# A change to a kernel

A Trainium2 kernel in raw Bass for eight cores. Each change is traced through the code before it is run; then its result is given, and at the end why.

## The inputs

From the reference program:

~~~python
D_MODEL = 1024
BATCH = 1
SEQ = 2048
DEPTH = 2
DEC_BATCH = 8
DEC_SEQ = 8
PAST_LEN = 8192
PAGE_SIZE = 128
SB_HEADS = 8
SB_HEAD_DIM = 64
SB_WIDTH = SB_HEADS * SB_HEAD_DIM
SB_BLOCK = 128
SB_BIAS_INIT = -6.0
GDN_HEADS = 4
GDN_DK = 128
GDN_DV = 128
GDN_QK_WIDTH = GDN_HEADS * GDN_DK
GDN_V_WIDTH = GDN_HEADS * GDN_DV
GDN_QKV_WIDTH = 2 * GDN_QK_WIDTH + GDN_V_WIDTH
GDN_CONV = 4
GDN_CHUNK = 64
SC_WIDTH = D_MODEL
SC_CONV = 3
AB_IN_COLS = 4 * SB_WIDTH + GDN_QKV_WIDTH + GDN_V_WIDTH + 2 * GDN_HEADS
AB_MIX_WIDTH = SB_WIDTH + GDN_V_WIDTH
L_AB = (DEPTH + 1) // 2
L_C = DEPTH // 2
NORM_EPS = 1e-6
kernel_name = "stickbreak_gdn_shortconv_hybrid_step"
_drawn_inputs = setup_inputs
def setup_inputs(seed: int = 0) -> dict:
    key = jax.random.key(seed)
    ks = jax.random.split(key, 24)
    f32 = jnp.float32
    n_pages = PAST_LEN // PAGE_SIZE
    n_used = DEC_BATCH * n_pages
    n_pool = n_used + max(1, n_used // 4)
    page_table = jax.random.permutation(ks[0], n_pool)[:n_used].reshape(DEC_BATCH, n_pages).astype(jnp.int32)
    dt = jnp.exp(jax.random.uniform(ks[1], (L_AB, GDN_HEADS), f32, np.log(1e-3), np.log(1e-1)))
    return {
        "x_prompt": jax.random.normal(ks[2], (BATCH, SEQ, D_MODEL), f32),
        "x_sample": jax.random.normal(ks[3], (DEC_BATCH, DEC_SEQ, D_MODEL), f32),
        "cache_sb_k": jax.random.normal(ks[4], (L_AB, n_pool, PAGE_SIZE, SB_HEADS, SB_HEAD_DIM), f32),
        "cache_sb_v": jax.random.normal(ks[5], (L_AB, n_pool, PAGE_SIZE, SB_HEADS, SB_HEAD_DIM), f32),
        "state_gdn": jax.random.normal(ks[6], (L_AB, DEC_BATCH, GDN_HEADS, GDN_DK, GDN_DV), f32) * GDN_DK ** -0.5,
        "state_gdn_conv": jax.random.normal(ks[7], (L_AB, DEC_BATCH, GDN_CONV - 1, GDN_QKV_WIDTH), f32),
        "state_sconv": jax.random.normal(ks[8], (L_C, DEC_BATCH, SC_CONV - 1, SC_WIDTH), f32),
        "page_table": page_table,
        "norm_w": 1.0 + 0.02 * jax.random.normal(ks[9], (DEPTH, D_MODEL), f32),
        "ab_w_in": jax.random.normal(ks[10], (L_AB, D_MODEL, AB_IN_COLS), f32) * D_MODEL ** -0.5,
        "ab_sb_bias": SB_BIAS_INIT + 0.5 * jax.random.normal(ks[19], (L_AB, SB_HEADS), f32),
        "ab_conv_w": jax.random.normal(ks[11], (L_AB, GDN_CONV, GDN_QKV_WIDTH), f32) * GDN_CONV ** -0.5,
        "ab_a_log": jnp.log(jax.random.uniform(ks[12], (L_AB, GDN_HEADS), f32, 1.0, 16.0)),
        "ab_dt_bias": dt + jnp.log(-jnp.expm1(-dt)),
        "ab_out_norm_w": 1.0 + 0.02 * jax.random.normal(ks[13], (L_AB, GDN_DV), f32),
        "ab_w_out": jax.random.normal(ks[14], (L_AB, AB_MIX_WIDTH, D_MODEL), f32) * AB_MIX_WIDTH ** -0.5,
        "sc_w_in": jax.random.normal(ks[15], (L_C, D_MODEL, 4 * SC_WIDTH), f32) * D_MODEL ** -0.5,
        "sc_conv_w": jax.random.normal(ks[16], (L_C, SC_CONV, SC_WIDTH), f32) * SC_CONV ** -0.5,
        "sc_w_out": jax.random.normal(ks[17], (L_C, SC_WIDTH, D_MODEL), f32) * SC_WIDTH ** -0.5,
        "final_norm_w": 1.0 + 0.02 * jax.random.normal(ks[18], (D_MODEL,), f32),
    }
def setup_inputs(seed=0):
    import zlib
    import numpy as np
    out = dict(_drawn_inputs(seed))
    spreads = {}
    factors = {'ab_sb_bias': 36.608,
     'ab_out_norm_w': 5.01,
     'final_norm_w': 8.407,
     'cache_sb_k': 8.0,
     'cache_sb_v': 8.0}
    for name, (base, spread) in spreads.items():
        noise = np.random.default_rng([zlib.crc32(name.encode()), seed]).standard_normal(out[name].shape)
        drawn = base * np.exp(spread * noise) if base else spread * noise
        out[name] = jnp.asarray(drawn.astype(out[name].dtype))
    for name, factor in factors.items():
        out[name] = (out[name] * factor).astype(out[name].dtype)
    return out
~~~

## The kernel

This version passes the check below. Parts that the changes do not touch are left out, as marked.

~~~python
from contextlib import ExitStack
import numpy as np
import concourse.bass as bass
from concourse import mybir
F32 = mybir.dt.float32
F32R = mybir.dt.float32r
I32 = mybir.dt.int32
ACT = mybir.ActivationFunctionType
ALU = mybir.AluOpType
P = 128
D = 1024
KC = D // P
NCORE = 8
SEQ = 2048
OWN = SEQ // NCORE
TS = 8
HALO = 8
T = SEQ + TS
WIN0 = SEQ - OWN - HALO
WQ = OWN + HALO
WIN = WQ + TS
EPS = 1e-6
SBH, SBD = 8, 64
SBW = SBH * SBD
GH = 4
PAGE = 128
NPAGE = 64
BA = 2 * GH
VB = SBW + BA
GDN_TAPS, SC_TAPS = 4, 3
GW = 412
# ... lines 32 to 34 left out
class Stage:
    def __init__(self, nc, name):
        self.nc, self.name, self.ctx, self.sems = nc, name, ExitStack(), []
# ... lines 38 to 43 left out
    def sb(self, name, shape, dt=F32):
        return self.ctx.enter_context(self.nc.sbuf_tensor(f"{self.name}_{name}", shape, dt))
    def psum(self, name, shape):
        return self.ctx.enter_context(self.nc.psum_tensor(f"{self.name}_{name}", shape, F32))
    def sem(self, name):
        self.sems.append(self.nc.alloc_semaphore(f"{self.name}_{name}"))
        return self.sems[-1]
    def block(self):
# ... lines 52 to 54 left out
def rows_and_split(nc, name, src, w_dram, w_rows_dram, xh, xl, rstd, raw, dst, stored, next_w):
    NX, NB, NRAW = 2, 4, 4
# ... lines 57 to 60 left out
    W = widths[-1]
# ... lines 62 to 65 left out
    with Stage(nc, name) as st:
        x = st.sb("x", [P, NX, KC, W])
        sq = st.sb("sq", [P, KC, W])
        total = st.sb("total", [P, 2, W])
# ... lines 70 to 76 stand in the diff
        acc = st.psum("acc", [P, NB, 512])
        w_in, const_set = st.sem("w_in"), st.sem("const_set")
        x_in = [st.sem(f"x_in{b}") for b in range(NX)]
        raw_in = [st.sem(f"raw_in{b}") for b in range(NRAW)]
        w_rounded, reduced = st.sem("w_rounded"), st.sem("reduced")
        w_split = [st.sem(f"w_split_{s}") for s in ("dve", "pool")]
        squared, row_summed, row_logs, row_set = (st.sem(s) for s in ("squared", "row_summed", "row_logs", "row_set"))
        summed, logged, factor_set = st.sem("summed"), st.sem("logged"), st.sem("factor_set")
        rounded, split_off = st.sem("rounded"), st.sem("split_off")
# ... lines 86 to 92 stand in the diff
                if n >= NX:
                    sp.wait_ge(split_off, (n - NX + 1) * KC)
                    sp.wait_ge(squared, n - NX + 1)
                sp.dma_start(x[:, n % NX, :, 0:widths[n]], by_chunk(src)[:, :, groups[n]]).then_inc(x_in[n % NX], 16)
            def load_weights(c):
                if c >= NRAW:
                    sp.wait_ge(*is_split(c - NRAW))
                sp.dma_start(raws[c % NRAW], w_rows_dram[:, c]).then_inc(raw_in[c % NRAW], 16)
# ... lines 101 to 122 left out
        def subtract_weights(eng, c):
            eng.wait_ge(w_rounded, c + 1)
            eng.tensor_tensor(lo[:, c], raws[c % NRAW], hi[:, c].bitcast(F32), ALU.subtract).then_inc(w_split[c % 2], 1)
        @block.gpsimd
        def _(pool):
            def reduce(n):
                pool.wait_ge(squared, n + 1)
                if n >= 2:
                    pool.wait_ge(summed, n - 1)
                for half in (4, 2):
                    pool.tensor_tensor(sq[:, 0:half, 0:widths[n]], sq[:, 0:half, 0:widths[n]],
                                       sq[:, half:2 * half, 0:widths[n]], ALU.add)
                    pool.drain()
                pool.tensor_tensor(total[:, n % 2, 0:widths[n]], sq[:, 0, 0:widths[n]], sq[:, 1, 0:widths[n]], ALU.add
                                   ).then_inc(reduced, 1)
            subtract_weights(pool, 1)
            subtract_weights(pool, 3)
            reduce(0)
            subtract_weights(pool, 5)
            subtract_weights(pool, 7)
            for n in range(1, NG):
                reduce(n)
# ... lines 145 to 150 left out
        def _(act):
# ... lines 152 to 171 left out
            def row(b):
# ... lines 173 to 202 left out
        def _(pe):
            pe.wait_ge(const_set, 2)
            def sums(n):
                pe.wait_ge(reduced, n + 1)
                b = batch_of[n]
                at = groups[n].start - groups[batches[b][0]].start
# ... lines 209 to 238 left out
        def _(dve):
            dve.memset(eps[:], EPS).then_inc(const_set, 1)
            dve.memset(mean[:], 1.0 / D).then_inc(const_set, 1)
            def subtract_x(n):
                for c in range(KC):
                    dve.wait_ge(rounded, n * KC + c + 1)
                    dve.scalar_tensor_tensor(xl[:, c, groups[n]], x[:, n % NX, c, 0:widths[n]], w[:, c:c + 1],
                                             xh[:, c, groups[n]].bitcast(F32), ALU.mult, ALU.subtract).then_inc(split_off, 1)
            dve.wait_ge(w_in, 16)
            subtract_x(0)
            subtract_weights(dve, 0)
            subtract_weights(dve, 2)
            subtract_x(1)
            subtract_weights(dve, 4)
            subtract_weights(dve, 6)
            for j in range(NJ):
                if j + 2 < NG:
                    subtract_x(j + 2)
                o, i = out_ready(dve, j, 1)
                dve.wait_ge(factor_set, j + 1)
                dve.tensor_scalar(o, i, factor[:, j:j + 1], None, ALU.mult).then_inc(dve_out, 1)
                if j == NG - 4:
                    next_w.subtract(dve, 0)
# ... lines 262 to 267 left out
        mm = pe.matmul(out, w_lo(c), x_hi(c), start=False, stop=(n == KC - 1))
    return mm
class Weights:
    def __init__(self, nc, w_dram, raw, hi, lo, loaded, rounded, ready):
        self.nc, self.w_dram, self.raw, self.hi, self.lo = nc, w_dram, raw, hi, lo
        self.loaded, self.rounded, self.ready, self.used = loaded, rounded, ready, None
        self.raws, self.splits = len(raw), len(hi)
    @classmethod
    def of_stage(cls, st, w_dram, raws, splits, used):
        raw = st.sb("w_raw", [P, raws, KC, P])
        hi, lo = (st.sb(s, [P, splits, KC, P], F32R) for s in ("w_hi", "w_lo"))
        tiles = lambda t: [t[:, n] for n in range(t.shape[1])]
        w = cls(st.nc, w_dram, tiles(raw), tiles(hi), tiles(lo), [st.sem(f"w_loaded{b}") for b in range(raws)],
# ... lines 281 to 285 left out
    def load(self, sp, n):
        if n >= self.raws:
            sp.wait_ge(self.ready, n - self.raws + 1)
        sp.dma_start(self.raw[n % self.raws], self.w_dram[n]).then_inc(self.loaded[n % self.raws], 16)
    def round(self, eng, n):
        eng.wait_ge(self.loaded[n % self.raws], n // self.raws * 16 + 16)
# ... lines 292 to 294 left out
        copy(self.hi[n % self.splits], self.raw[n % self.raws]).then_inc(self.rounded, 1)
    def subtract(self, eng, n):
        eng.wait_ge(self.rounded, n + 1)
        eng.tensor_tensor(self.lo[n % self.splits], self.raw[n % self.raws],
                          self.hi[n % self.splits].bitcast(F32), ALU.subtract).then_inc(self.ready, 1)
    def product(self, pe, out, n, xh, xl, cols, x_split=None, order=range(KC)):
# ... lines 301 to 303 left out
def convolve(dve, parts, w, taps):
    for i in range(taps):
        for y, x in parts:
            v = x[:, i:i + y.shape[-1]]
            if i == 0:
                ins = dve.tensor_scalar(y, v, w[:, 0:1], None, ALU.mult)
            else:
                ins = dve.scalar_tensor_tensor(y, v, w[:, i:i + 1], y, ALU.mult, ALU.add)
        if i < taps - 1:
# ... lines 313 to 319 stand in the diff
    wide = lambda n: len(blocks[n][1]) > 1
    kind = lambda n: blocks[n][2]
# ... lines 322 to 324 left out
    nth = lambda of, n: of.index(n) + 1
# ... lines 326 to 332 left out
    def sums_behind(n, m):
        if n - 2 not in normed:
            return []
        count, last = len(blocks[n - 2][1]), len(blocks[n][1]) - 1
        return [g for g in range(count) if min(g + 1, last) == m]
    with Stage(nc, name) as st:
# ... lines 339 to 341 left out
            w.add_split(*(st.sb(f"{s}{n}", [P, KC, P], F32R)[:] for s in ("w_hi", "w_lo")))
# ... lines 343 to 349 stand in the diff
        acc = st.psum("acc", [P, NB, 512])
        ss = st.psum("ss", [P, 2, 512])
        const_set, par_in = st.sem("const_set"), st.sem("par_in")
# ... lines 353 to 359 stand in the diff
        def buffer(n):
            at = same(n).index(n)
            b, of = (y_wide, wide_stored) if wide(n) else (y_short, short_stored)
            return b[:, at % len(of), 0:width[n]], of[at % len(of)], at // len(of) * 16
        @block.sync
        def _(sp):
            def store(n):
# ... lines 367 to 372 stand in the diff
                if n + AHEAD < NBLK:
                    w.load(sp, n + AHEAD)
                if 1 <= n <= NBLK:
                    if kind(n - 1) == "plain":
                        sp.wait_ge(copied, first_item[n])
                        store(n - 1)
                    elif kind(n - 1) != "qk":
                        sp.wait_ge(activated, nth(silu, n - 1))
                        store(n - 1)
                if n - 3 in normed:
                    sp.wait_ge(scaled, sums_before[n - 3] + len(blocks[n - 3][1]))
                    store(n - 3)
            sp.wait_ge(tail_out, len(conv))
            sp.dma_start(tail_dram, tail[:]).then_inc(tail_stored, 16)
            sp.wait_ge(tail_stored, 16)
            for n in range(NBLK):
# ... lines 389 to 394 stand in the diff
            def sum_of(n, m):
                k, g = sums_before[n] + m, parts(n)[m]
                pe.wait_ge(squared, k + 1)
                if k >= 2:
                    pe.wait_ge(logs, k - 1)
                pe.matmul(ss[:, k % 2, 0:g.stop - g.start], ones[:], sq[:, k % 2, 0:g.stop - g.start],
                          start=True, stop=True).then_inc(summed, 1)
            for n in range(NBLK):
                pe.wait_ge(w.ready, n + 1)
                for k in range(first_item[n], first_item[n + 1]):
                    if k >= NB:
                        pe.wait_ge(copied, k - NB + 1)
                    g = items[k][1]
                    w.product(pe, acc[:, k % NB, 0:g.stop - g.start], n, xh, xl, g).then_inc(product, 1)
                    for m in sums_behind(n, k - first_item[n]):
                        sum_of(n - 2, m)
        @block.scalar
        def _(act):
            act.wait_ge(const_set, 2)
            def square(n, m):
# ... lines 415 to 421 stand in the diff
                for m, g in enumerate(parts(n)):
# ... lines 423 to 435 stand in the diff
                if n - 2 in normed:
                    roots(n - 2)
                if n + AHEAD < NBLK:
                    w.round(act, n + AHEAD)
                if n in silu:
                    y, _, _ = buffer(n)
                    if n in conv:
                        act.wait_ge(convolved, nth(conv, n))
                    else:
                        act.wait_ge(copied, first_item[n + 1])
                    nc.scalar.activation(y, y, ACT.Silu).then_inc(activated, 1)
                if n in normed:
                    act.wait_ge(activated, nth(silu, n))
                    for m in range(min(2, len(parts(n)))):
                        square(n, m)
        @block.vector
        def _(dve):
            dve.memset(ones[:], 1.0).then_inc(const_set, 1)
            dve.memset(eps[:], EPS).then_inc(const_set, 1)
# ... lines 455 to 462 left out
            def copy(n, k, to):
                g = items[k][1]
                at = g.start - cols[n].start
                dve.wait_ge(product, k + 1)
                dve.tensor_tensor(to[:, at:at + g.stop - g.start], acc[:, k % NB, 0:g.stop - g.start], rstd[:, g], ALU.mult
                                  ).then_inc(copied, 1)
            def scale_behind(n, m):
                for at in sums_behind(n, m):
                    y, _, _ = buffer(n - 2)
                    k, g = sums_before[n - 2] + at, parts(n - 2)[at]
                    dve.wait_ge(root_set, k + 1)
                    dve.scalar_tensor_tensor(y[:, g], y[:, g], blocks[n - 2][5], root[:, k % 2, 0:g.stop - g.start],
                                             ALU.mult, ALU.mult).then_inc(scaled, 1)
            for n in range(NBLK):
                ks = range(first_item[n], first_item[n + 1])
                y, _, _ = buffer(n)
# ... lines 479 to 485 left out
                else:
                    i = blocks[n][4]
                    prompt, taps = width[n] - TS, par[:, i, H:]
                    early = parts(n)[-1].start
# ... lines 490 to 494 left out
                    if early:
                        dve.drain()
                        convolve(dve, [(y[:, 0:early], x[:, 0:H + early])], taps, GDN_TAPS)
                    copy(n, ks[-1], x[:, H:])
                    dve.drain()
                    dve.tensor_copy(xs[:, H:], x[:, H + prompt:H + prompt + TS])
                    dve.drain()
                    dve.tensor_copy(tail[:, i, 0:H], x[:, prompt:prompt + H])
                    dve.tensor_copy(tail[:, i, H:], xs[:, TS:]).then_inc(tail_out, 1)
                    convolve(dve, [(y[:, early:prompt], x[:, early:H + prompt]), (y[:, prompt:prompt + TS], xs)],
                             taps, GDN_TAPS).then_inc(convolved, 1)
                    dve.drain()
                    scale_behind(n, len(ks) - 1)
                    if n + AHEAD < NBLK:
                        w.subtract(dve, n + AHEAD)
def constants():
# ... lines 511 to 531 stand in the diff
    NB = NFULL + 1
    PART = 4
    N = NPAIR * NB
    STEPS = [(i, b) for g in range(0, NPAIR, 2) for b in reversed(range(NB)) for i in (g, g + 1)]
    with Stage(nc, name) as st:
        q_raw, q = (st.sb(s, [P, NPAIR, WQ]) for s in ("q_raw", "q"))
# ... lines 538 to 555 stand in the diff
        totals, plus, carried, weights = (st.sem(s) for s in ("totals", "plus", "carried", "weights"))
        used, gated, stored = st.sem("used"), st.sem("gated"), st.sem("stored")
        block = st.block()
        FIRST = NFULL - PART
        SPLIT = 113
        def where(s):
            i, b = STEPS[s]
            at = b * KB - WIN0
# ... lines 564 to 566 left out
        def load_keys(eng, i, late):
            rows = slice(i * P, (i + 1) * P)
            if late:
                eng.dma_start(k[:, i, NFULL, 1:REST + 1], k_dram[rows, NFULL * KB:SEQ - 1]).then_inc(k_in[i][0], 16)
            blocks = slice(FIRST, NFULL) if late else slice(0, FIRST)
            eng.dma_start(k[:, i, blocks, 1:], k_dram[rows, blocks.start * KB:blocks.stop * KB].rearrange("d (b k) -> d b k", k=KB)
                          ).then_inc(k_in[i][int(not late)], 16)
        def load_values(eng, i, late):
            cols = slice(i * P, (i + 1) * P)
            rows = lambda b, n: bass.AP(vb_dram.tensor, (b * KB - 1) * VB + cols.start, [[VB, P], [KB * VB, n], [1, P]])
            if late:
                eng.dma_start(v[0:REST + 1, i, NFULL], vb_dram[NFULL * KB - 1:SEQ - 1, cols]).then_inc(v_in[i][0], 16)
                eng.dma_start(v[:, i, FIRST:NFULL], rows(FIRST, PART)).then_inc(v_in[i][0], 16)
                return
            eng.dma_start(v[:, i, 1:FIRST], rows(1, FIRST - 1)).then_inc(v_in[i][1], 16)
            for at, to in ((1, SPLIT), (SPLIT, P)):
                eng.dma_start(v[at:to, i, 0], vb_dram[at - 1:to - 1, cols]).then_inc(v_in[i][1], 16)
        @block.sync
# ... lines 585 to 597 stand in the diff
                sync.dma_start(gate[:, i], win_dram[(Z0 + i) * P:(Z0 + i + 1) * P, 0:WQ]).then_inc(gate_in[i], 16)
            for late in (True, False):
                for i in range(2, NPAIR):
                    load_keys(sync, i, late)
                    load_values(sync, i, late)
# ... lines 603 to 608 stand in the diff
            pool.memset(k[:, :, :, 0:1], 0.0)
            pool.memset(total[:], 0.0)
            pool.drain()
            pool.sem_inc(zeros_set, 1)
            for g in range(0, NPAIR, 2):
                for n in range(2):
                    for i in (g, g + 1):
                        pool.wait_ge(v_in[i][n], (32, 48)[n])
# ... lines 617 to 625 stand in the diff
                pe.wait_ge(q_scaled, i + 1)
                if b == NFULL:
# ... lines 628 to 631 left out
                    pe.wait_ge(weights, s - 2)
                    pe.wait_ge(totals, totals_by(s))
# ... lines 634 to 645 stand in the diff
                    if d > c:
                        mm = pe.matmul(z[0:rows, s % 3, h, c:d], ident[0:rows, 0:rows], masked[0:rows, m:m + d - c],
                                       start=False, stop=True, skip_group_check=True)
                mm.then_inc(carried, 1)
            def apply(s):
                i, b, rows, c, _, _ = where(s)
# ... lines 652 to 670 left out
        def _(act):
            act.dma_start(q_raw[:, 1], win_dram[(Q0 + 1) * P:(Q0 + 2) * P, 0:WQ]).then_inc(q_in[1], 16)
            load_keys(act, 1, True)
            load_values(act, 1, True)
            nc.scalar.preload_act_table_set("natural_log_exp_and_others")
            def weigh(s):
                _, _, rows, c, _, _ = where(s)
                act.wait_ge(carried, s + 1)
                if s >= 3:
                    act.wait_ge(used, s - 2)
                nc.scalar.activation(a[0:rows, s % 3, :, c:], z[0:rows, s % 3, :, c:WQ], ACT.Exp).then_inc(weights, 1)
            for s in range(N + 1):
                if s < N:
                    _, _, rows, c, _, _ = where(s)
                    t_s = t[0:rows, s % 2, :, c:]
                    act.wait_ge(scores, s + 1)
                    if s >= 2:
                        act.wait_ge(plus, s - 1)
                    nc.scalar.activation(t_s, z[0:rows, s % 3, :, c:WQ], ACT.Exp).then_inc(exps, 1)
                    act.wait_ge(exps, s + 1)
                    nc.scalar.activation(t_s, t_s, ACT.Ln, bias=1.0).then_inc(logs, 1)
                if s >= 1:
# ... lines 693 to 720 stand in the diff
            def gate_pair(i):
                dve.wait_ge(used, N // 2 * (i // 2) + 2 * NB - 1 + i % 2)
                dve.wait_ge(gate_in[i], 16)
                dve.tensor_tensor(o[:, i], out[:, i % 2, 0:WQ], gate[:, i], ALU.mult).then_inc(gated, 1)
            scale(0)
            scale(1)
            dve.wait_ge(zeros_set, 1)
            for s in range(N):
                i, b, rows, c, d, m = where(s)
# ... lines 730 to 740 left out
                sp_s = sp[0:rows, s % 3, :, c:]
                dve.wait_ge(logs, s + 1)
                if s >= 3:
# ... lines 744 to 749 stand in the diff
                                      .to_broadcast([rows, 2, d - c]), ALU.mult)
                    dve.drain()
# ... lines 752 to 757 left out
def head_constants():
    r = np.arange(2 * SBH * TS)[:, None]
    half, head, query = r // 32 % 2, r % 32 // TS, r % TS
# ... lines 761 to 763 left out
    return np.repeat(np.arange(P, dtype=np.int32)[:, None], NPAGE, 1)
BLK = 32
PER = P // BLK
HALF = P // 2
def gdn_and_pages(nc, name, kv_dram, q_dram, vb_dram, win_dram, rate_dram, out_w_dram, consts, same_block_dram, state_dram,
# ... lines 769 to 773 left out
    ALL = NCH + 1
    FIRST_OUT = WIN0 // P
    GROUP = P // (H * PER)
    NGROUP = NCH // GROUP
# ... lines 778 to 782 left out
    before = lambda j, n=1: ORDER[ORDER.index(j) - n] if ORDER.index(j) >= n else None
    out_before = lambda j: outs[outs.index(j) - 1] if outs.index(j) else None
    NP = 4
    NX = NPAGE // NP
# ... lines 787 to 790 left out
    W = NP * HQ
    HALF_Q, VH = HQ // 2, SBW // 2
# ... lines 793 to 836 left out
    blocks, solved, solved_t = (nc.dram_tensor(f"{name}_{s}", (NGROUP * P, BLK * BLK), F32, kind="Internal").ap()
# ... lines 838 to 840 left out
    def block_rows(m, j, d):
        rows = m[j * H * PER:(j + 1) * H * PER].rearrange("(h d) (i c) -> d i h c", d=PER, c=BLK)
# ... lines 843 to 846 left out
    with Stage(nc, name) as st:
# ... lines 848 to 854 left out
        beta, g, tmp, log_beta, minus_gc, gc, gcb, k_scale, to_last, eg_last = (st.sb(s, [P, ALL, H]) for s in (
            "beta", "g", "tmp", "log_beta", "minus_gc", "gc", "gcb", "k_scale", "to_last", "eg_last"))
        ss, rstd = (st.sb(s, [P, H]) for s in ("ss", "rstd"))
        ones, eps = st.sb("ones", [P, P]), st.sb("eps", [P, 1])
        ident_r = st.sb("ident_r", [P, P], F32R)
        from_here, later = (next_w.hi[0][:, n * KC // 2:(n + 1) * KC // 2] for n in range(2))
# ... lines 861 to 870 left out
        ev, vb, kd = mat("ev"), mat("vb"), mat("kd")
# ... lines 872 to 874 left out
        pages, row = (st.sb(s, [P, NPAGE], I32) for s in ("pages", "row"))
        index = pages
# ... lines 877 to 881 left out
        bias = st.sb("bias", [1, SBH])
        bias_rows = st.sb("bias_rows", [P, 1])
# ... lines 884 to 896 left out
        const_in, ba_in, state_in, const_set = (st.sem(s) for s in ("const_in", "ba_in", "state_in", "const_set"))
        zeros_set, zeros_y_set, cleared = st.sem("zeros_set"), st.sem("zeros_y_set"), st.sem("cleared")
# ... lines 899 to 909 left out
        table_in, proj_in, bias_in, late_in = (st.sem(s) for s in ("table_in", "proj_in", "bias_in", "late_in"))
# ... lines 911 to 915 left out
        absolute, shrunk, logs = st.sem("absolute"), st.sem("shrunk"), st.sem("logs")
        plus, summed, carried, weights, used = (st.sem(s) for s in ("plus", "summed", "carried", "weights", "used"))
        masked_out, head_picked, page_done = st.sem("masked_out"), st.sem("head_picked"), st.sem("page_done")
        block = st.block()
# ... lines 920 to 1037 left out
        def _(pool):
            def gather(x):
                if x >= NX:
                    return
                b = x % NBUF
                if x >= NBUF:
                    pool.wait_ge(used, x - NBUF + 1)
                for p in range(NP):
                    at = index[:, x * NP + p:x * NP + p + 1]
                    pool.indirect_dma_start(kvp[b][:, p], None, pool_dram, bass.IndirectOffsetOnAxis(ap=at, axis=0)
                                            ).then_inc(page_in[b], 16)
            pool.memset(kv[:, 4], 0.0).then_inc(zeros_set, 1)
            pool.wait_ge(indexed, 1)
            gather(0)
            for s in (y_s[:], y2[:], yt32[:], y[:], yt64[:], r32[:]):
                pool.memset(s, 0.0)
            pool.drain()
            pool.memset(r64[:], 0.0).then_inc(zeros_y_set, 1)
            for x in range(1, NBUF):
                gather(x)
            for step, j in STEPS:
                if step == "page_apply":
                    gather(j + NBUF)
# ... lines 1061 to 1399 left out
            dve.tensor_copy(ident_r[:], consts["ident"][:])
            dve.tensor_copy(from_here, four(consts["from_here"][:]))
            dve.tensor_copy(later, four(consts["later"][:]))
# ... lines 1403 to 1425 left out
                dve.tensor_scalar(s[:, NCH], s[:, NCH], consts["upto"][:, TS - 1:TS], None, ALU.mult)
# ... lines 1427 to 1446 left out
            dve.tensor_copy(mask_new[:].rearrange("k (n q) -> k n q", q=TS), each_head(consts["not_earlier"][0:TS, 0:TS]))
# ... lines 1448 to 1573 left out
def finish(nc, name, mix_dram, gate, w, x_dram, par_dram, norm1_dram, norm2_dram, y_dram, tail_dram,
# ... lines 1575 to 1577 left out
    NB = 6
    OUT0, SC, OUT1, NW = 0, KC, 5 * KC, 6 * KC
    AHEAD = 2
    with Stage(nc, name) as st:
# ... lines 1582 to 1586 left out
        mix = st.sb("mix", [P, KC - GH, WIN])
        h0, h1, h2, xn, sq = (full(s) for s in ("h0", "h1", "h2", "xn", "sq"))
        mix_hi, mix_lo, xn_hi, xn_lo, y_hi, y_lo = (full(s, F32R) for s in (
            "mix_hi", "mix_lo", "xn_hi", "xn_lo", "y_hi", "y_lo"))
        rstd = st.sb("rstd", [P, 2, WIN])
# ... lines 1592 to 1599 left out
        ss = st.psum("ss", [P, 2, 512])
        const_set, params_in, mix_in, h0_in = (st.sem(s) for s in ("const_set", "params_in", "mix_in", "h0_in"))
        mix_rounded, mix_split = st.sem("mix_rounded"), st.sem("mix_split")
        added, squared, summed, rstd_log, rstd_set = (st.sem(s) for s in (
            "added", "squared", "summed", "rstd_log", "rstd_set"))
        scaled, xn_rounded, xn_split = st.sem("scaled"), st.sem("xn_rounded"), st.sem("xn_split")
        u_out, gb_out, gz_out, cu_out = (st.sem(s) for s in ("u_out", "gb_out", "gz_out", "cu_out"))
        gated, y_rounded, y_split, tail_out = (st.sem(s) for s in ("gated", "y_rounded", "y_split", "tail_out"))
        block = st.block()
# ... lines 1609 to 1619 left out
        def _(sp):
            sp.dma_start(mix[:], by_chunk(mix_dram[0:SBW])).then_inc(mix_in, 16)
            sp.dma_start(h0[:], by_chunk(x_dram)).then_inc(h0_in, 16)
            sp.dma_start(par[:], par_dram).then_inc(params_in, 16)
            sp.dma_start(norm_w[:, 0], norm1_dram).then_inc(params_in, 16)
            sp.dma_start(norm_w[:, 1], norm2_dram).then_inc(params_in, 16)
            for n in range(w.raws, NW):
                w.load(sp, n)
            sp.wait_ge(tail_out, KC)
            sp.dma_start(tail_dram, tail[:]).then_inc(stored, 16)
            for c in range(KC):
                sp.wait_ge(scaled, KC + c + 1)
                sp.dma_start(y_dram[c * P:(c + 1) * P], xn[:, c]).then_inc(stored, 16)
            sp.wait_ge(stored, 16 * (1 + KC))
            sp.wait_ge(states_stored, 32)
        @block.tensor
        def _(pe):
            pe.wait_ge(const_set, 1)
            def multiply(n, hi, lo, split=None):
                pe.wait_ge(w.ready, n + 1)
                if n >= NB:
                    pe.wait_ge(*bank_free(n - NB))
                w.product(pe, banked(n), n, hi, lo, slice(0, WIN), split, MIX_ORDER if n < SC else range(KC)).then_inc(product, 1)
            def sums(i, c):
                pe.wait_ge(squared, i * KC + c + 1)
                pe.matmul(ss[:, i, 0:WIN], mean[:], sq[:, c], start=(c == 0), stop=(c == KC - 1)).then_inc(summed, 1)
            for i, (first, hi, lo, split) in enumerate(((OUT0, mix_hi, mix_lo, mix_split), (OUT1, y_hi, y_lo, y_split))):
                for c in range(KC):
                    multiply(first + c, hi, lo, split if c == 0 else None)
                    if c >= 2:
                        sums(i, c - 2)
                sums(i, KC - 2)
                sums(i, KC - 1)
                if i == 0:
                    for n in range(SC, OUT1):
                        multiply(n, xn_hi, xn_lo, xn_split if n == SC else None)
        @block.scalar
        def _(act):
# ... lines 1658 to 1667 left out
            def root(i):
# ... lines 1669 to 1705 left out
        def _(dve):
# ... lines 1707 to 1721 left out
            def add(i, c):
# ... lines 1723 to 1726 left out
            def scale(i):
# ... lines 1728 to 1740 left out
            for j in range(KC):
# ... lines 1742 to 1747 left out
                dve.tensor_tensor(x[:, H:], banked(n + 2), u[:, b], ALU.mult).then_inc(cu_out, 1)
# ... lines 1749 to 1752 left out
                dve.drain()
                dve.tensor_copy(tail[:, j, 0:H], x[:, WQ:WQ + H])
                dve.tensor_copy(tail[:, j, H:], xs[:, TS:]).then_inc(tail_out, 1)
# ... lines 1756 to 1758 left out
                dve.drain()
# ... lines 1760 to 1762 left out
                dve.drain()
                dve.wait_ge(gz_out, j + 1)
                dve.tensor_tensor(y_j, y_j, gz[:, b], ALU.mult).then_inc(gated, 1)
# ... lines 1766 to 1768 left out
            for c in range(KC):
                add(1, c)
            scale(1)
def hybrid_step(nc, i, o, tmp):
    vb_stored = [nc.alloc_semaphore(f"vb_stored{b}") for b in range(2)]
    pw_loaded = [nc.alloc_semaphore(f"pw_loaded{b}") for b in range(2)]
    pw_rounded, pw_ready = nc.alloc_semaphore("pw_rounded"), nc.alloc_semaphore("pw_ready")
# ... lines 1776 to 1782 stand in the diff
        raw_tiles = [raw[:, n * KC * P:(n + 1) * KC * P].rearrange("p (c n) -> p c n", c=KC) for n in range(2)]
        hi, lo = (sb(s, [P, KC, P], F32R)[:] for s in ("pw_hi0", "pw_lo0"))
        plain = lambda n: (i["w_proj"][n], CTX, "plain", o["k"][n * P:(n + 1) * P])
        window = lambda n: (i["w_proj"][SBW // P + n], OWN_WINDOW, "gate" if n >= Z0 else "plain", tmp["win"][n * P:(n + 1) * P])
        def delta(part, h):
            n = 3 * h + part
            _, groups, factor = GDN_PLAN[n]
            dst = tmp["gdn_kv"][(2 * h + part - 1) * P:(2 * h + part) * P] if part else tmp["gdn_q"][h * P:(h + 1) * P]
            return i["w_gdn"][n], groups, "v" if part == 2 else "qk", dst, n, factor
        blocks = []
        for h in range(GH):
            between = (window(Q0 + 2 * h), window(Q0 + 2 * h + 1)) if h < 2 else (window(GZ0 + 2 * h - 4), window(GZ0 + 2 * h - 3))
            blocks += [delta(1, h), between[0], plain(h), between[1], delta(2, h), delta(0, h)]
# ... lines 1796 to 1805 stand in the diff
            bufs = [sb(f"buf{n}", [P, 4 * KC * P]) for n in range(3)]
# ... lines 1807 to 1809 left out
            gdn_and_pages(nc, "gdn", tmp["gdn_kv"], tmp["gdn_q"], o["vb"], tmp["win"], i["rate"], i["out_norm_w"], consts,
                          i["join_halves"], i["state"], o["k"], i["sb_bias"], i["sb_bias_rows"], i["pages"], i["page_rows"],
# ... lines 1812 to 1814 left out
    nc.clear_and_free_semaphores([*vb_stored, *pw_loaded, pw_rounded, pw_ready, tail_stored, states_stored, y_stored, *w_loaded, w_rounded, w_ready])
# ... lines 1816 to 1824 left out
def kernel(x_prompt, x_sample, cache_sb_k, cache_sb_v, state_gdn, state_gdn_conv, state_sconv, page_table,
# ... lines 1826 to 1869 left out
    dram = lambda n, s, dt, kind: nc.dram_tensor(n, s, dt, kind=kind).ap()
    i = {n: dram(f"in_{n}", v.shape, mybir.dt.from_np(v.dtype), "ExternalInput") for n, v in maps[0].items()}
    o = {n: dram(f"out_{n}", s, F32, "ExternalOutput") for n, s in outs.items()}
    tmp = {n: dram(f"tmp_{n}", s, F32, "Internal") for n, s in temps.items()}
# ... lines 1874 to 1876 left out
    def rows(of, heads):
# ... lines 1878 to 1889 left out
    sp, ss = tails("tail_sc", list(range(KC)))
    return (y_p, y_s, k_p, v_p, k_s, v_s, c(results[-1]["new_state"][0])[None, None],
            np.stack([r["new_state"][1] for r in results])[None], gp, gs, sp, ss)
~~~

## The check

Each version is built for the chip and then run in the instruction-level simulator with its race detector on. The run must end, and the outputs must be finite and agree with the reference within bounds. A version can fail by a data race, a semaphore race, a deadlock, NaN or inf, wrong values, a read of memory that it has not written, or a refusal by the build. The simulator fills memory that was never written with NaN and refuses most reads of bytes that still belong to an earlier tile.

## Change 1, to the kernel above

~~~diff
--- before.py
+++ after.py
@@ -70,7 +70,6 @@
         w = st.sb("w", [P, KC])
         mean, eps = st.sb("mean", [P, P]), st.sb("eps", [P, 1])
         factor = st.sb("factor", [P, NJ])
-        raw_more = st.sb("raw_more", [P, VB])
         hi, lo = (st.sb(s, [P, KC, VB], F32R) for s in ("hi", "lo"))
         out = st.sb("out", [P, 2, VB])
         ss, st_ = st.psum("ss", [P, 2, 512]), st.psum("st", [P, 2, 512])
@@ -86,7 +85,7 @@
         product, act_out, dve_out = st.sem("product"), st.sem("act_out"), st.sem("dve_out")
         block = st.block()
         is_split = lambda c: (w_split[c % 2], c // 2 + 1)
-        raws = [raw[:, n * VB:(n + 1) * VB] for n in range(NRAW - 1)] + [raw_more[:]]
+        raws = [raw[:, n * VB:(n + 1) * VB] for n in range(NRAW - 1)] + [out[:, 1]]
         @block.sync
         def _(sp):
             def load_x(n):
@@ -313,7 +312,7 @@
             dve.drain()
     return ins
 GDN_PLAN = [x for h in range(GH) for x in ((h, OWN_WINDOW, P ** -0.5), (GH + h, CTX, 1.0), (2 * GH + h, CTX, None))]
-def project(nc, name, blocks, par_dram, xh, xl, rstd, w, tail_dram, tail_stored):
+def project(nc, name, blocks, par_dram, xh, xl, rstd, w, bias_dram, bias_key, ones_r, tail_dram, tail_stored):
     H = GDN_TAPS - 1
     NPAR = H + GDN_TAPS
     NBLK, NB, NS, AHEAD = len(blocks), 6, 4, 3
@@ -343,7 +342,11 @@
         x = st.sb("x", [P, H + T])
         xs = st.sb("xs", [P, H + TS])
         y_wide, y_short = st.sb("y_wide", [P, 2, T]), st.sb("y_short", [P, NS, WIN])
-        sq, root = st.sb("sq", [P, 2, GW]), st.sb("root", [P, 2, GW])
+        sq = st.sb("sq", [P, 2, GW])
+        root = sq
+        bias, bias_lo, bias_pair = (st.sb(s, [P, SBH]) for s in ("bias", "bias_lo", "bias_pair"))
+        bias_hi = st.sb("bias_hi", [P, SBH], F32R)
+        first_row = st.sb("first_row", [P, 2])
         par = st.sb("par", [P, len(conv), NPAR])
         tail = st.sb("tail", [P, len(conv), 2 * H])
         ones, eps = st.sb("ones", [P, P]), st.sb("eps", [P, 1])
@@ -353,7 +356,7 @@
         convolved, activated = st.sem("convolved"), st.sem("activated")
         squared, summed, logs = st.sem("squared"), st.sem("summed"), st.sem("logs")
         root_set, scaled = st.sem("root_set"), st.sem("scaled")
-        tail_out = st.sem("tail_out")
+        tail_out, bias_in = st.sem("tail_out"), st.sem("bias_in")
         wide_stored = [st.sem(f"wide_stored{b}") for b in range(2)]
         short_stored = [st.sem(f"short_stored{b}") for b in range(NS)]
         block = st.block()
@@ -367,6 +370,8 @@
                 y, stored, _ = buffer(n)
                 sp.dma_start(blocks[n][3], y).then_inc(stored, 16)
             sp.dma_start(par[:], par_dram).then_inc(par_in, 16)
+            for row in (0, 1, SBD, SBD + 1):
+                sp.dma_start(bias[row:row + 1], bias_dram).then_inc(bias_in, 16)
             for n in range(2, AHEAD):
                 w.load(sp, n)
             for n in range(NBLK + 4):
@@ -389,6 +394,34 @@
                 if n not in [m for m in range(NBLK) for l in same(m) if l > m and buffer(l)[1] is buffer(m)[1]]:
                     _, stored, before = buffer(n)
                     sp.wait_ge(stored, before + 16)
+        @block.gpsimd
+        def _(pool):
+            pool.memset(bias_key[:].bitcast(F32), 0.0)
+            pool.memset(ones_r[:].bitcast(F32), 1.0)
+            pool.memset(first_row[:], 0.0)
+            pool.drain()
+            for at in (0, SBD):
+                pool.memset(first_row[at:at + 1, 0:1], 1.0)
+            pool.drain()
+            pool.tensor_scalar(first_row[:, 1:2], first_row[:, 0:1], -1.0, 1.0, ALU.mult, ALU.add)
+            pool.drain()
+            pool.wait_ge(const_set, 2)
+            pool.wait_ge(bias_in, 64)
+            for at in (0, SBD):
+                r = slice(at, at + 2)
+                pool.tensor_copy(bias_hi[r], bias[r])
+                pool.drain()
+                pool.tensor_tensor(bias_lo[r], bias[r], bias_hi[r].bitcast(F32), ALU.subtract)
+                pool.drain()
+                pool.tensor_scalar(bias_lo[r], bias_lo[r], first_row[r, 1:2], None, ALU.mult)
+                pool.tensor_scalar(bias_pair[r], bias_hi[r].bitcast(F32), first_row[r, 0:1], None, ALU.mult)
+                pool.drain()
+                pool.tensor_tensor(bias_pair[r], bias_pair[r], bias_lo[r], ALU.add)
+                pool.drain()
+                for i in range(SBH // 2):
+                    h = 2 * i + at // SBD
+                    pool.tensor_scalar(bias_key[r, i, 1:], ones[r, 0:P - 1], bias_pair[r, h:h + 1], None, ALU.mult)
+            pool.drain()
         @block.tensor
         def _(pe):
             pe.wait_ge(const_set, 2)
@@ -415,7 +448,7 @@
                 k, g = sums_before[n] + m, parts(n)[m]
                 y, _, _ = buffer(n)
                 if k >= 2:
-                    act.wait_ge(summed, k - 1)
+                    act.wait_ge(scaled, k - 1)
                 nc.scalar.activation(sq[:, k % 2, 0:g.stop - g.start], y[:, g], ACT.Square).then_inc(squared, 1)
             def roots(n):
                 nc.scalar.preload_act_table_set("natural_log_exp_and_others")
@@ -423,13 +456,11 @@
                     k = sums_before[n] + m
                     r = root[:, k % 2, 0:g.stop - g.start]
                     act.wait_ge(summed, k + 1)
-                    if k >= 2:
-                        act.wait_ge(scaled, k - 1)
                     nc.scalar.activation(r, ss[:, k % 2, 0:g.stop - g.start], ACT.Ln, bias=eps[:, 0:1]).then_inc(logs, 1)
+                    act.wait_ge(logs, k + 1)
+                    nc.scalar.activation(r, r, ACT.Exp, scale=-0.5).then_inc(root_set, 1)
                     if m + 2 < len(parts(n)):
                         square(n, m + 2)
-                    act.wait_ge(logs, k + 1)
-                    nc.scalar.activation(r, r, ACT.Exp, scale=-0.5).then_inc(root_set, 1)
             for n in range(1, AHEAD):
                 w.round(act, n)
             for n in range(NBLK):
@@ -511,21 +542,21 @@
     k, q = np.arange(P)[:, None], np.arange(P)[None, :]
     mats = dict(
         ident=k == q,
-        suffix=-1.0 * (k >= q),
         suffix0=-1.0 * ((k >= q) | (k == 0)),
         earlier=k < q,
         not_earlier=-1e30 * (k >= q),
+        suffix=-1.0 * (k >= q),
         upto=k <= q,
         later=-1e30 * (k > q),
         from_here=1e30 * (q >= k),
     )
     assert list(mats) == CONST
     return np.stack([m.astype(np.float32) for m in mats.values()], 1)
-CONST = ["ident", "suffix", "suffix0", "earlier", "not_earlier", "upto", "later", "from_here"]
+CONST = ["ident", "suffix0", "earlier", "not_earlier", "suffix", "upto", "later", "from_here"]
 def join_halves():
     k, c = np.arange(P)[:, None], np.arange(P // 2)[None, :]
     return -1.0 * (k // 32 == 1 - c // 32).astype(np.float32)
-def prompt_attention(nc, name, k_dram, vb_dram, win_dram, bias_dram, consts, held, const_dram, mix):
+def prompt_attention(nc, name, k_dram, vb_dram, win_dram, bias_key, ones_r, consts, held, const_dram, mix):
     NPAIR, KB = SBH // 2, P - 1
     NFULL = (SEQ - 1) // KB
     REST = SEQ - 1 - NFULL * KB
@@ -538,18 +569,14 @@
         k = st.sb("k", [P, NPAIR, NB, P])
         v = st.sb("v", [P, NPAIR, NB, P])
         gate, o = (st.sb(s, [P, NPAIR, WQ]) for s in ("gate", "o"))
-        bias, bias_lo, bias_pair = (st.sb(s, [P, SBH]) for s in ("bias", "bias_lo", "bias_pair"))
-        bias_hi = st.sb("bias_hi", [P, SBH], F32R)
-        bias_rows = st.sb("bias_rows", [P, NPAIR, WQ], F32R)
-        ones = st.sb("ones", [P, WQ])
-        is_key = st.sb("is_key", [P, P], F32R)
         ident, suffix, earlier, masked = (consts[s] for s in ("ident", "suffix0", "earlier", "not_earlier"))
         total = st.sb("total", [1, 2, 2, WQ])
         t, sp, a = (st.sb(s, [P, n, 2, WQ]) for s, n in (("t", 2), ("sp", 3), ("a", 3)))
         z = st.psum("z", [P, 3, 2, 512])
         out = st.psum("out", [P, 2, 512])
-        consts_in = st.sem("consts_in")
-        bias_in, const_set, zeros_set = st.sem("bias_in"), st.sem("const_set"), st.sem("zeros_set")
+        consts_in, later_consts_in = st.sem("consts_in"), st.sem("later_consts_in")
+        NFIRST = CONST.index("suffix")
+        zeros_set = st.sem("zeros_set")
         q_in, gate_in = ([st.sem(f"{s}{i}") for i in range(NPAIR)] for s in ("q_in", "gate_in"))
         k_in, v_in, v_set = ([[st.sem(f"{s}{i}{n}") for n in range(2)] for i in range(NPAIR)] for s in ("k_in", "v_in", "v_set"))
         q_scaled, scores, exps, logs = (st.sem(s) for s in ("q_scaled", "scores", "exps", "logs"))
@@ -585,13 +612,12 @@
         def _(sync):
             sync.dma_start(q_raw[:, 0], win_dram[Q0 * P:(Q0 + 1) * P, 0:WQ]).then_inc(q_in[0], 16)
             load_keys(sync, 0, True)
-            sync.dma_start(held[:], const_dram).then_inc(consts_in, 16)
-            for row in (0, 1, SBD, SBD + 1):
-                sync.dma_start(bias[row:row + 1], bias_dram).then_inc(bias_in, 16)
+            sync.dma_start(held[:, 0:NFIRST], const_dram[:, 0:NFIRST]).then_inc(consts_in, 16)
             load_values(sync, 0, True)
             for i in range(2):
                 load_keys(sync, i, False)
                 load_values(sync, i, False)
+            sync.dma_start(held[:, NFIRST:], const_dram[:, NFIRST:]).then_inc(later_consts_in, 16)
             for i in range(NPAIR):
                 if i >= 2:
                     sync.dma_start(q_raw[:, i], win_dram[(Q0 + i) * P:(Q0 + i + 1) * P, 0:WQ]).then_inc(q_in[i], 16)
@@ -603,6 +629,7 @@
             for i in range(NPAIR):
                 sync.wait_ge(gated, i + 1)
                 sync.dma_start(mix[i * P:(i + 1) * P, 0:WQ], o[:, i]).then_inc(stored, 16)
+            sync.wait_ge(later_consts_in, 16)
             sync.wait_ge(stored, 16 * NPAIR)
         @block.gpsimd
         def _(pool):
@@ -617,9 +644,7 @@
                         pool.memset(v[0:1, i, (FIRST, 0)[n]:(NB, FIRST)[n]], 0.0).then_inc(v_set[i][n], 1)
         @block.tensor
         def _(pe):
-            pe.wait_ge(const_set, 1)
             pe.wait_ge(zeros_set, 1)
-            pe.wait_ge(consts_in, 16)
             head = [slice(h * SBD, (h + 1) * SBD) for h in range(2)]
             def score(s):
                 i, b, rows, c, _, _ = where(s)
@@ -634,12 +659,13 @@
                 for h in range(2):
                     pe.matmul(z[0:rows, s % 3, h, c:WQ], k[head[h], i, b, 0:rows], q[head[h], i, c:], start=True, stop=False)
                 for h in range(2):
-                    mm = pe.matmul(z[0:rows, s % 3, h, c:WQ], is_key[head[h], 0:rows], bias_rows[head[h], i, c:],
+                    mm = pe.matmul(z[0:rows, s % 3, h, c:WQ], bias_key[head[h], i, 0:rows], ones_r[head[h], c:],
                                    start=False, stop=True)
                 mm.then_inc(scores, 1)
             def carry(s):
                 _, _, rows, c, d, m = where(s)
                 pe.wait_ge(plus, s + 1)
+                pe.wait_ge(consts_in, 16)
                 for h in range(2):
                     mm = pe.matmul(z[0:rows, s % 3, h, c:WQ], suffix[0:rows, 0:rows], sp[0:rows, s % 3, h, c:], start=False,
                                    stop=True, skip_group_check=True)
@@ -693,28 +719,6 @@
                     weigh(s - 1)
         @block.vector
         def _(dve):
-            dve.memset(bias_rows[:].bitcast(F32), 0.0)
-            dve.memset(is_key[:].bitcast(F32), 0.0)
-            dve.memset(ones[:], 1.0)
-            dve.drain()
-            dve.wait_ge(bias_in, 64)
-            dve.wait_ge(consts_in, 16)
-            for at in (0, SBD):
-                r = slice(at, at + 2)
-                dve.tensor_copy(bias_hi[r], bias[r])
-                dve.tensor_copy(is_key[r, 1:], ones[r, 0:KB])
-                dve.drain()
-                dve.tensor_tensor(bias_lo[r], bias[r], bias_hi[r].bitcast(F32), ALU.subtract)
-                dve.drain()
-                dve.tensor_scalar(bias_lo[r], bias_lo[r], ident[r, at + 1:at + 2], None, ALU.mult)
-                dve.drain()
-                dve.scalar_tensor_tensor(bias_pair[r], bias_hi[r].bitcast(F32), ident[r, at:at + 1], bias_lo[r], ALU.mult, ALU.add)
-                dve.drain()
-                for i in range(NPAIR):
-                    h = 2 * i + at // SBD
-                    dve.tensor_scalar(bias_rows[r, i], ones[r], bias_pair[r, h:h + 1], None, ALU.mult)
-            dve.drain()
-            dve.sem_inc(const_set, 1)
             def scale(i):
                 dve.wait_ge(q_in[i], 16)
                 dve.tensor_scalar(q[:, i], q_raw[:, i], SBD ** -0.5, None, ALU.mult).then_inc(q_scaled, 1)
@@ -744,6 +748,8 @@
                     dve.wait_ge(carried, s - 2)
                 dve.scalar_tensor_tensor(sp_s, t[0:rows, s % 2, :, c:], 25.0, z[0:rows, s % 3, :, c:WQ], ALU.min, ALU.max)
                 dve.drain()
+                if s == 0:
+                    dve.wait_ge(consts_in, 16)
                 if d > c:
                     dve.tensor_tensor(sp[0:rows, s % 3, :, c:d], sp[0:rows, s % 3, :, c:d],
                                       earlier[0:rows, m:m + d - c].rearrange("p (h c) -> p h c", h=1)
@@ -1776,7 +1782,9 @@
     tail_stored, states_stored, y_stored = (nc.alloc_semaphore(f"{s}_stored") for s in ("tail", "states", "y"))
     w_loaded = [nc.alloc_semaphore(f"w_loaded{b}") for b in range(6)]
     w_rounded, w_ready = nc.alloc_semaphore("w_rounded"), nc.alloc_semaphore("w_ready")
-    with ExitStack() as early:
+    with ExitStack() as bias_held, ExitStack() as early:
+        bias_key = bias_held.enter_context(nc.sbuf_tensor("bias_key", [P, SBH // 2, P], F32R))
+        ones_r = bias_held.enter_context(nc.sbuf_tensor("ones_r", [P, WQ], F32R))
         sb = lambda name, shape, dt=F32: early.enter_context(nc.sbuf_tensor(name, shape, dt))
         xh, xl, rstd = sb("xh", [P, KC, T], F32R), sb("xl", [P, KC, T], F32R), sb("rstd", [P, T])
         raw = sb("raw", [P, 2 * KC * P])
@@ -1796,10 +1804,11 @@
         blocks += [window(Z0 + n) for n in range(SBW // P)]
         w = Weights(nc, [b[0] for b in blocks], raw_tiles, [hi], [lo], pw_loaded, pw_rounded, pw_ready)
         rows_and_split(nc, "rows", i["x"], i["norm_w0"], i["w_rows"], xh, xl, rstd, raw, o["vb"], vb_stored, w)
-        project(nc, "proj", blocks, i["par_gdn"], xh, xl, rstd, w, o["tail_gdn"], tail_stored)
-    with nc.sbuf_tensor("consts", [P, len(CONST), P], F32) as held:
+        project(nc, "proj", blocks, i["par_gdn"], xh, xl, rstd, w, i["sb_bias"], bias_key, ones_r, o["tail_gdn"], tail_stored)
+        early.close()
+        held = bias_held.enter_context(nc.sbuf_tensor("consts", [P, len(CONST), P], F32))
         consts = {s: held[:, n] for n, s in enumerate(CONST)}
-        prompt_attention(nc, "pattn", o["k"], o["vb"], tmp["win"], i["sb_bias"], consts, held, i["const"], tmp["mix"])
+        prompt_attention(nc, "pattn", o["k"], o["vb"], tmp["win"], bias_key, ones_r, consts, held, i["const"], tmp["mix"])
         with ExitStack() as late:
             sb = lambda name, shape, dt=F32: late.enter_context(nc.sbuf_tensor(name, shape, dt))
             gate, state = sb("gate", [P, GH, WIN]), sb("state", [P, 2, GH, P])
~~~

### Trace

1. The diff, hunk by hunk.
- `raw_more` goes. `raws[3]` becomes `out[:, 1]` in `rows_and_split`, so the fourth weight buffer is the odd output buffer.
- `project` gains `bias_dram`, `bias_key`, `ones_r`, `bias`, `bias_lo`, `bias_pair`, `bias_hi`, `first_row` and `bias_in`. `root` becomes an alias of `sq`.
- The sync engine loads four bias rows, and a new gpsimd program builds `bias_key` and `ones_r`.
- `square` waits on `scaled` where it waited on `summed`. `roots` drops its `scaled` wait and issues Exp before the next `square`.
- `CONST` is reordered and loaded in two parts, with `later_consts_in`.
- `prompt_attention` loses the Vector bias preamble and `const_set`. Scores use `bias_key` against `ones_r`, and `consts_in` waits move to `carry` and to the Vector loop.
- `bias_held` wraps `early`, and `early.close()` comes before `consts` is allocated.

2. `raws[3] = out[:, 1]`. Chunks 3 and 7 use it. `load_weights(7)` waits for `is_split(3)`, which is `w_split[1] >= 2`. Pool subtracts 1, 3, 5, 7, so the value 2 means chunk 3 has been read. Can output 1 be written while chunk 7 is still being read? The product of any token group contracts over all eight chunks of `lo`, and Pool's subtract of chunk 7 must come before such a product. The waits of `out_ready` and of the PE's product are left out, so only the dependence of the arithmetic is visible. The shape `[P, VB]` matches.

3. The new gpsimd program. `first_row` is zeroed and drained, then set to 1 at rows 0 and 64, and drained again. Column 1 becomes `1 - first_row`. `bias_in >= 64` covers four DMAs of 16, and `const_set >= 2` covers `ones`. Row 0 of `bias_pair` is hi·1 + lo·0 and row 1 is hi·0 + lo·1, so the pair holds hi and lo, with drains between dependent operations. `bias_key[r, i, 1:]` takes 127 elements and `ones[r, 0:P - 1]` gives 127. Key column 0 stays 0, as `is_key[r, 1:]` had it. All operands are in SBUF, which GpSimd may access. The starts 0 and 64 are legal quadrant starts.

4. Aliasing `root` on `sq`, looked at for data hazards. For item k the slot is `k % 2`. Square writes it and the PE reads it. Ln overwrites it after `summed >= k + 1`, Exp follows after `logs >= k + 1`, and the Vector engine reads it before `scaled`. The next user of the slot is square k + 2, which waits for `scaled >= k + 1`. That closes the overwrite. The price is that square k now needs item k - 2 to be fully scaled, so the question is whether that can happen in time.

5. Item numbers. The order per head is `delta(1,h)`, window, plain, window, `delta(2,h)`, `delta(0,h)`. Kind "qk" sits at blocks 6h (CTX) and 6h + 5 (OWN_WINDOW). The definition of `normed` is left out, but `blocks[n][5]` is a scale factor only for these blocks, and `store(n - 3)` covers the kind that the other branch excludes. A CTX block of T = 2056 with parts of at most GW = 412 has at least five parts, taken as five. The own window of 272 columns fits one part. So block 0 has k = 0..4, block 5 has k = 5, and block 6 has k = 6..10.

6. First block. At the end of Activation's turn 0, squares 0 and 1 need no wait. In turn 2 `roots(0)` waits for `summed >= 1`, which the PE gives within block 2. Ln and Exp run, then `square(0, 2)` waits for `scaled >= 1`. The Vector engine reaches `scale_behind` for block 0 in its own block 2, and `root_set >= 1` is already there. Putting Exp before `square` is what makes this work. The middle and last trips, squares 3 and 4, need `scaled >= 2` and `>= 3` and go the same way. Block 0 ends with `scaled` = 5. In the Vector branch for plain and window blocks, the position of `scale_behind` relative to `w.subtract` is left out.

7. Block 5. At the end of turn 5, square k = 5 waits for `scaled >= 4`, which holds. Its sum is issued by the PE in block 7 (`sum_of(n - 2, m)`), its root by Activation in turn 7 (`if n - 2 in normed: roots(n - 2)`), and its scaling by the Vector engine in block 7 (`scale_behind`, `y = buffer(n - 2)`).

8. Block 6, normed directly after block 5. Turn 6 of Activation has 4 in place of `n - 2`, and block 4 is the "v" block, so it calls no `roots`. It runs Silu, then `for m in range(min(2, ...)): square(n, m)`.
- `square(6, 0)`: k = 6 waits for `scaled >= 5`, which block 0 supplies.
- `square(6, 1)`: k = 7 waits for `scaled >= 6`, which is item 5 scaled.
Item 5 is scaled after `dve.wait_ge(root_set, 6)`. The sixth `root_set` comes from `roots(5)`, issued on Activation only in turn 7, behind this `square`. The Activation queue is strict FIFO, so it cannot be passed.

9. Can anything else break that cycle? The old wait was `summed >= 6`. The PE gives that in its block 7 without Activation's turn 7, because weights 7 were rounded in turn 4 and square 5 was done in turn 5. The new wait needs Activation's own later instruction. `scaled` is incremented only in `scale_behind`. If the own window had two parts, items 5 and 6 would belong to block 5, and square 7 would still need item 5. The part count does not save it.

10. What remains in attention. The removed Vector preamble carried `consts_in`. The first Vector use of `earlier` now waits at `s == 0`, and `carry` waits before `suffix` and `ident`. `NFIRST` is 4 and covers all four matrices used there, and the stage ends with a wait on `later_consts_in`. `bias_key` and `ones_r` are written in `project`, before this stage. The first score therefore needs only `zeros_set` and its `q`, `k` and slot waits.

11. Space. `project` gains 2048 + 1056 bytes held, plus 128 for the bias tiles and 8 for `first_row`, and loses 3296, a net of -56. `rows_and_split` gains 3104 and loses 2080, a net of +1024. Its total cannot be formed, because `W` is not shown.

12. Weighing. The aliasing is guarded against overwrites, but the guard makes Activation wait in turn 6 for a `scaled` value that depends on `root_set` from its own turn 7. That is certain on every schedule and comes before attention. The `out[:, 1]` reuse and the 1 KiB growth are only residual doubts. The forecast is a deadlock in `project` at `square(6, 1)`.

Verdict before the run: it deadlocks (chance of passing: 3 in 100).

### Result

The version deadlocked.

~~~text
DeadlockException: Deadlock detected!
simulate(): machine quiescent with 11 timeline(s) still parked — deadlock:
  Core 0: DVE waits for ACT, ACT waits for DVE.
  Core 0: DVE is stuck at I-4692 (TensorScalarPtr, kernel.py:505): proj_root_set (Sem126) is 5 and must be >= 6. ACT I-4309 (Activation, kernel.py:461) would add 1, but comes 3 instructions after I-4304, where ACT is stuck; 18 more instructions would add to it.
  Core 0: ACT is stuck at I-4304 (Activation, kernel.py:452): proj_scaled (Sem127) is 5 and must be >= 6. DVE I-4692 (TensorScalarPtr, kernel.py:505) would add 1, but DVE is stuck at it; 18 more instructions would add to it.
  Core 0: SP is stuck at I-2112 (DMACopy, kernel.py:371): proj_scaled (Sem127) is 5 and must be >= 6. DVE I-4692 (TensorScalarPtr, kernel.py:505) would add 1, but DVE is stuck at it; 18 more instructions would add to it.
  Core 0: PE is stuck at I-2937 (EventSemaphore, just before kernel.py:433): proj_squared (Sem123) is 7 and must b
~~~

## Trying a fix

Step 8 found this fault: Activation at `square(6, 1)` needs `proj_scaled` 6, and DVE needs `proj_root_set` 6 from `roots(5)`, three instructions later on ACT. The repair keeps the alias and the guard, and moves that second square behind `roots(5)`; the PE entry is cut.

~~~diff
--- before.py
+++ after.py
@@ -467,4 +467,7 @@
                 if n - 2 in normed:
                     roots(n - 2)
+                    if n - 1 in normed:
+                        for m in range(1, min(2, len(parts(n - 1)))):
+                            square(n - 1, m)
                 if n + AHEAD < NBLK:
                     w.round(act, n + AHEAD)
@@ -478,5 +481,5 @@
                 if n in normed:
                     act.wait_ge(activated, nth(silu, n))
-                    for m in range(min(2, len(parts(n)))):
+                    for m in range(min(1 if n - 1 in normed else 2, len(parts(n)))):
                         square(n, m)
         @block.vector
~~~

Square 7 now follows the sixth `root_set` in turn 7 and precedes PE's sums for block 6 in block 8; blocks 12 and 18 match. `squared` keeps its order and total, and no bytes are added. The new risk is `round(10)` waiting behind the scaling of item 5. DVE stopped at that scaling, so it likely precedes `subtract(10)`. A race or wrong value later in attention could still have been hidden, but passing is likelier. Chance of passing: 84 in 100.

The patched version passed the check.

The run confirms that the wait cycle is gone and that nothing it hid fails this check; the patched version was not run on a chip. The patch cures the fault and gives up issuing the second square of blocks 6, 12 and 18 a turn early. `w.round(10)` came behind square 7 before the patch as well; the guard on `scaled` is what puts it behind the scaling of item 5. "precedes PE's sums for block 6" holds only from item 7 on: item 6's sum needs `squared` 7, not square 7. That `scale_behind` precedes `subtract(10)` rested on left-out lines.

## Why change 1 failed

The deciding rule comes from the printed code: an engine's in-order queue must not wait for a count that only a later instruction of the same queue makes possible. Before the change a separate `root` let `square` wait for `summed` alone, which the PE supplies without Activation's next turn. A chip would likely hang too (not run): the Trainium skill page on PSUM calls the ScalarE and VectorE queues strict FIFO.

The trace in hindsight. The forecast was right. Step 8 decided it; step 7 placed item 5's root and its scaling, and step 9 showed that the old `summed` wait avoids the cycle.

The part counts in step 5 rested on left-out `normed` and group definitions; the message's total of 24 over four heads agrees with five plus one per head. Step 2 rested on left-out `out_ready` and product waits. Step 6 left the place of `scale_behind` in the unprinted branch open, and block 0's five scalings completed. The patched version keeps the `out[:, 1]` reuse and the 1 KiB growth in `rows_and_split`, so neither doubt was a fault under this check.

To carry over. When two buffers are merged and a reuse wait moves to a later consumer's semaphore, follow the wait across block boundaries, including a short block directly before a long one. Check that the awaited increment does not depend on an instruction behind the wait in the same engine's queue, and count how many items are in flight against the slots.
